# A change to a kernel

A Trainium2 kernel in raw Bass. Each change is traced through the code before it is run; then its result is given, and at the end why.

## The inputs

From the reference program:

~~~python
D_MODEL = 1024
BATCH = 1
SEQ = 512
DEPTH = 2
GRID_W = 64
Q_BLOCK = 128
ROPE_THETA = 10000.0
EPS = 1e-6
GQA_HEADS = 8
GQA_KV_HEADS = 2
GQA_GROUP = GQA_HEADS // GQA_KV_HEADS
GQA_HEAD_DIM = 64
GQA_WIDTH = GQA_HEADS * GQA_HEAD_DIM
GQA_KV_WIDTH = GQA_KV_HEADS * GQA_HEAD_DIM
MLA_HEADS = 8
MLA_Q_RANK = 256
MLA_KV_RANK = 128
MLA_NOPE_DIM = 64
MLA_ROPE_DIM = 32
MLA_V_DIM = 64
MLA_QK_DIM = MLA_NOPE_DIM + MLA_ROPE_DIM
MLA_WIDTH = MLA_HEADS * MLA_V_DIM
MIX_WIDTH = GQA_WIDTH + MLA_WIDTH
IN_SIZES = (GQA_WIDTH, GQA_KV_WIDTH, GQA_KV_WIDTH, MLA_Q_RANK, MLA_KV_RANK + MLA_ROPE_DIM)
IN_WIDTH = sum(IN_SIZES)
IN_OFFSETS = tuple(int(v) for v in np.cumsum(IN_SIZES)[:-1])
MEM_TOKENS = 256
MEM_HEADS = 4
MEM_HEAD_DIM = 128
MEM_WIDTH = MEM_HEADS * MEM_HEAD_DIM
N_EXPERTS = 16
EXPERT_FF = 512
EC_CAPACITY_FACTOR = 2
CHUNK = 64
D_MIX = D_MODEL
A_WIDTH = D_MIX // 4
A_HEADS = 4
A_HEAD_DIM = A_WIDTH // A_HEADS
A_BLOCK = 128
POOL_WINDOWS = (2, 4, 8, 16)
def setup_inputs(seed=0):
    out = dict(first_inputs(seed))
    for name, value in second_inputs(seed + 1).items():
        if name != "x":
            out[name + "_2"] = value
    return out
def setup_inputs(seed=0):
    import zlib
    import numpy as np
    out = dict(_drawn_inputs(seed))
    spreads = {}
    factors = {'ln_mem': 7.04, 'ln_mem_kv': 4.555, 'a_vnorm_g_2': 4.468, 'conv_b_2': 2.714}
    for name, (base, spread) in spreads.items():
        noise = np.random.default_rng([zlib.crc32(name.encode()), seed]).standard_normal(out[name].shape)
        drawn = base * np.exp(spread * noise) if base else spread * noise
        out[name] = __import__('jax').numpy.asarray(drawn.astype(out[name].dtype))
    for name, factor in factors.items():
        out[name] = (out[name] * factor).astype(out[name].dtype)
    return out
~~~

## The kernel

This version passes the check below. Parts that the changes do not touch are left out, as marked.

~~~python
from contextlib import ExitStack
import concourse.bass as bass
from concourse import mybir
F32 = mybir.dt.float32
F32R = mybir.dt.float32r
ALU = mybir.AluOpType
ACT = mybir.ActivationFunctionType
AX = mybir.AxisListType
EPS = 1e-6
KB = 1024
NT = 4
D = 1024
NSTAGE = 6
NW = 3
# ... lines 15 to 32 left out
    def mark(self, *keys):
        self.n += self.step
        for k in keys:
            self.val[k] = self.n
        return self.sem, self.step
    def point(self, *key):
        self.val[key] = self.n
    def at(self, *key):
        assert not self.strict or key in self.val, key
        return self.sem, self.val.get(key, 0)
# ... lines 43 to 47 left out
    def wait_ge(self, sem, value):
        if self.seen.get(id(sem), 0) < value:
            self.eng.wait_ge(sem, value)
            self.seen[id(sem)] = value
# ... lines 52 to 70 left out
class Order:
# ... lines 72 to 81 left out
    def do(self, *step):
        self.steps.append(step)
# ... lines 84 to 88 left out
    def drop(self, u):
        b = self.banks[u[0]]
        assert b["held"] and b["n"] - 1 == u[1]
        self.turn += 1
        b["held"], b["since"] = False, self.turn
# ... lines 94 to 103 left out
    def load(self, after=None):
        i = self.loaded
        if i >= min(NCH, self.limit):
            return
        self.loaded += 1
        self.do("load", i, after)
# ... lines 110 to 117 left out
    def do_split(self):
        i = self.split
        if i in ROUTE:
            return False
        if i >= min(NCH, self.limit) or (i >= NW and i - NW not in self.rel):
            return False
        while self.loaded <= i:
            self.load()
        self.split += 1
        self.do("whi", i)
        if self.held is None:
            self.do("wlo", i)
        else:
            self.held.append(i)
        self.load()
        return True
# ... lines 134 to 151 left out
    def fm(self, src, ns, N=512):
# ... lines 153 to 159 left out
    def tm(self, src, K, ntile, out, before={}):
        us = [self.take() for _ in range(ntile)]
# ... lines 162 to 173 left out
    def feat(self, s, ntile, k):
        us = [self.take() for _ in range(4)]
# ... lines 176 to 178 left out
    def om(self, src, K, h, out, before={}):
        us = [self.take() for _ in range(4)]
        for c in range(K // 2):
# ... lines 182 to 184 left out
            for j in range(4):
# ... lines 186 to 188 left out
                self.do("om", i, us[j], src, c, j, last, j == 3)
                if last:
                    out(4 * h + j, us[j], ("om", i, j))
            self.rel.add(i)
    def residual(self, ns):
        def go(f, u, key):
            self.do("add", (ns,), f, u, key)
            self.drop(u)
            self.prep(ns, f)
        return go
    def prep(self, ns, f):
        self.do("prep", ns, f)
        if SRC[ns][0] == "moe":
            return
        if f:
            self.do("low", ns, f - 1)
# ... lines 205 to 217 stand in the diff
            self.do("nturn", ns, u, part)
            self.drop(u)
    def head(self, ns, s, scaled=True):
# ... lines 221 to 230 stand in the diff
            two.append(self.fm(s, None))
        self.scale(ns, third)
        if scaled:
            for i, u in two:
                self.do("rs", ns, i, u, 128)
        return two
# ... lines 237 to 332 left out
        ns = 3 * l
# ... lines 334 to 441 left out
        ns = 3 * l + 1
# ... lines 443 to 521 left out
    def moe(self, l):
# ... lines 523 to 550 left out
        parts = [(m, half) for m in range(NT) for half in range(2)]
# ... lines 552 to 670 left out
    def mixer2(self, l):
        s = ("mix2", l)
        self.do("point", "mixer2", l)
        ns = 6 + 2 * l
# ... lines 675 to 679 left out
        def parts():
            for n in range(8):
                if self.yf[n] and not self.yt[n] and self.pairs > n // 2 - (n > 5):
                    self.do("part", l, n)
                    self.yt[n] = True
# ... lines 685 to 794 left out
    def ffn(self, l):
        s = ("ffn", l)
        ns = 7 + 2 * l
# ... lines 798 to 828 left out
        def turn(m):
            for half in range(2):
                u = self.take()
                self.do("xt", m, half, u)
                self.drop(u)
        self.do("fg_load", l)
        def close(h):
# ... lines 836 to 842 stand in the diff
        self.tm(("inner", l), 22, NT, close(0), {2 * m + 2: lambda m=m: turn(m) for m in range(NT)})
        self.tm(("inner", l), 22, NT, close(1))
# ... lines 845 to 866 stand in the diff
            self.moe(l)
        for l in range(2):
            self.mixer2(l)
            self.ffn(l)
# ... lines 871 to 873 left out
def acts_of(hi, lo, n):
    return [(hi[:, k, :], lo[:, k, :]) for k in range(n)]
def f(ap):
    return ap.bitcast(F32)
class Layout:
    def __init__(self, nc, ps, dram):
        self.ps, self.dram = ps, dram
        n = [0]
        def at(name, off, shape, dt=F32):
            n[0] += 1
            return nc.alloc_sbuf_tensor_at(f"{name}_{n[0]}", shape, dt, offset=B0 + off)
        def A(name, off, shape, dt=F32):
            return at(name, OA + off, shape, dt)
        def T(name, off, shape, dt=F32):
            return at(name, OT + off, shape, dt)
        self.x = at("x", OX, [128, 8, 512])
# ... lines 890 to 895 stand in the diff
        self.mcs = at("mcs", OC + 1408 + 4 * KB, [128, 512])
        oc = OC + 1408 + 6 * KB
        self.vecs = at("vecs", oc, [128, NV])
        oc += NV * 4 + (-NV * 4) % 32
        self.st = at("st", oc, [128, 256])
# ... lines 901 to 919 left out
        self.xt = at("xt", OH, [128, NT, D])
# ... lines 921 to 924 left out
        self.one = c0[:, C_ONE:C_ONE + 1]
# ... lines 926 to 928 left out
        self.whi = [at(f"whi{i}", OWH + 4 * KB * i, [128, 1024], F32R) for i in range(NW)]
        self.wlo = [at(f"wlo{i}", OWL + 4 * KB * i, [128, 1024], F32R) for i in range(NW)]
# ... lines 931 to 1022 left out
        self.fg = T("fg", 0, [128, D])
        h8 = acts_of(self.hTh, self.hTl, 8)
        self.acts = {}
# ... lines 1026 to 1064 left out
SRC = {0: ("mix", 0), 1: ("mem", 0), 2: ("moe", 0), 3: ("mix", 1), 4: ("mem", 1), 5: ("moe", 1), 6: ("mix2", 0),
# ... lines 1066 to 1075 left out
def vec1(M, l, n, k=0):
    c = l * NV1 + V1[n][0] + k
    return M.vecs[:, c:c + 1]
def vec2(M, l, n, k=0):
# ... lines 1080 to 1086 left out
def pe_program(eng, S, M, steps):
# ... lines 1088 to 1094 left out
    def warm(o, n):
        for _ in range(n):
            pe.matmul(o[:, 0:128], M.ident, M.ident, start=True, stop=True)
    def operand(src, k):
        s, l = src
        q.wait_ge(*S.act.at("hi", src, k))
        if s == "y" and k < 4:
            q.wait_ge(*S.pool.at("lo", src, k))
        else:
            q.wait_ge(*S.dve.at("lo", src, k))
        return M.acts[src][k]
    q.wait_ge(*S.c0.at("c0"))
    for name, *a in steps:
        if name == "point":
            S.pe.point("point", *a)
        elif name == "feat":
            (s, l), us, ntile, k0 = a
            for m in range(ntile):
                q.wait_ge(*S.dve.at("mj", l, m))
                for k, u in enumerate(us, k0):
# ... lines 1115 to 1119 left out
        elif name == "x_turn":
            us, = a
            for m in range(NT):
                q.wait_ge(*S.x_in[m].at("x_in"))
                for k, u in enumerate(us):
                    t = pe.transpose(M.ps[u[0]][:, m * 128:(m + 1) * 128], M.xn[:, m, k * 128:(k + 1) * 128], M.ident)
                    if m == NT - 1:
                        t.then_inc(*S.pe.mark(("x_turn", k)))
# ... lines 1128 to 1144 stand in the diff
            k, u = a
            if k == 0:
                claim(u)
            q.wait_ge(*S.act.at("nsq", 6, k))
            for m in range(NT):
# ... lines 1150 to 1152 left out
        elif name == "nstat":
            ns, u = a
            o = claim(u)
            q.wait_ge(*S.pool.at("nacc", ns, 6 if SRC[ns][0] == "moe" else 7))
            parts = [M.nacc]
            if SRC[ns][0] == "moe":
                q.wait_ge(*S.act.at("nsq", ns, 7))
                parts.append(M.nsq[1])
            for m in range(NT):
                for i, x in enumerate(parts):
                    t = pe.matmul(o[:, m:m + 1], x[:, m * 128:(m + 1) * 128], M.one, start=i == 0, stop=i == len(parts) - 1)
            t.then_inc(*S.pe.mark(("nstat", ns)))
        elif name == "nturn":
# ... lines 1166 to 1170 left out
            else:
                q.wait_ge(*S.pool.at("npow", ns))
# ... lines 1173 to 1176 left out
        elif name == "fm":
            i, u, src, N = a
            q.wait_ge(*S.whi.at("w", i))
            q.wait_ge(*S.wlo.at("w", i))
            o = claim(u)[:, 0:N]
            wh, wl = M.whi[i % NW], M.wlo[i % NW]
            for k in range(8):
                h, lo = wh[:, k * 128:(k + 1) * 128], wl[:, k * 128:(k + 1) * 128]
                ah, al = operand(src, k)
# ... lines 1186 to 1189 left out
        elif name == "route":
            l, i, u = a
            o = claim(u)
            q.wait_ge(*S.wlo.at("w", i))
# ... lines 1194 to 1198 left out
        elif name == "om":
            i, u, src, c, j, last, lastj = a
            q.wait_ge(*S.whi.at("w", i))
            q.wait_ge(*S.wlo.at("w", i))
# ... lines 1203 to 1205 left out
            for kk in range(2):
                r = slice(kk * 512 + 128 * j, kk * 512 + 128 * j + 128)
                h, lo = M.whi[i % NW][:, r], M.wlo[i % NW][:, r]
                ah, al = operand(src, 2 * c + kk)
# ... lines 1210 to 1218 left out
        elif name == "tm":
            i, u, src, c, m, last, lastm = a
            q.wait_ge(*S.whi.at("w", i))
            q.wait_ge(*S.wlo.at("w", i))
# ... lines 1223 to 1225 left out
            for kk in range(2):
                h, lo = (w[i % NW][:, kk * 512:(kk + 1) * 512] for w in (M.whi, M.wlo))
                ah, al = (y[:, m * 128:(m + 1) * 128] for y in operand(src, 2 * c + kk))
# ... lines 1229 to 1247 left out
        elif name == "turned":
# ... lines 1249 to 1252 left out
            if rb is None:
                q.wait_ge(*S.pool.at("pow", l, tile))
# ... lines 1255 to 1269 left out
        elif name == "mq":
            l, h, u, i0, i1 = a
            o = claim(u)[:, :]
            for k, i in enumerate((i0, i1)):
                q.wait_ge(*S.whi.at("w", i))
                q.wait_ge(*S.wlo.at("w", i))
                ah, al = M.cqh[:, k, :], M.cql[:, k, :]
                q.wait_ge(*S.act.at("hi", ("cq", l), k))
                q.wait_ge(*S.dve.at("lo", ("cq", l), k))
# ... lines 1279 to 1283 left out
        elif name == "mk":
            l, p, u, i = a
            o = claim(u)[:, :]
            q.wait_ge(*S.whi.at("w", i))
            q.wait_ge(*S.wlo.at("w", i))
            q.wait_ge(*S.act.at("hi", ("ck", l), 0))
            q.wait_ge(*S.dve.at("lo", ("ck", l), 0))
# ... lines 1291 to 1295 left out
        elif name == "vm":
            l, m, u, i = a
            o = claim(u)[:, :]
            ah, al = (y[:, 0, m * 128:(m + 1) * 128] for y in (M.ckh, M.ckl))
            h, lo = (w[i % NW][:, 512:1024] for w in (M.whi, M.wlo))
# ... lines 1301 to 1442 left out
        elif name == "xt":
# ... lines 1444 to 1448 left out
            t.then_inc(*S.pe.mark(("xt", m, half)))
# ... lines 1450 to 1587 left out
def act_program(eng, S, M, steps):
    q, ac = Queue(eng), eng
    def copy(o, i, *keys, f=ACT.Copy, **kw):
        return ac.activation(o, i, f, **kw).then_inc(*S.act.mark(*keys))
    for name, *a in steps:
        if name == "point":
# ... lines 1594 to 1604 stand in the diff
                q.wait_ge(*S.pe.at("x_turn", k))
                copy(M.x[:, k, :], M.ps[u[0]][:, :], ("x", 0, k), ("free",) + u)
        elif name == "prep":
            ns, k = a
# ... lines 1609 to 1615 stand in the diff
        elif name == "nturn":
            ns, u, part = a
            q.wait_ge(*S.pe.at("nturn", ns, part))
            copy((M.R0 if part else M.R[ns])[:, :], M.ps[u[0]][:, :], ("R", ns, part), ("free",) + u)
        elif name == "whi":
            i, = a
            q.wait_ge(*S.stage[i % NSTAGE].at("load", i))
# ... lines 1623 to 1626 left out
            ac.activation(M.whi[i % NW][:, :], M.stage[i % NSTAGE][:, :], ACT.Copy).then_inc(*S.whi.mark(("w", i)))
        elif name == "wroute":
            S.whi.point("w", a[1])
        elif name == "whi_half":
            l, i, h = a
            c = slice(512 * h, 512 * h + 512)
            q.wait_ge(*S.stage[i % NSTAGE].at("load", i))
            q.wait_ge(*S.pe.at("w", i - NW))
            ac.activation(M.whi[i % NW][:, c], M.stage[i % NSTAGE][:, c], ACT.Copy).then_inc(*S.whi.mark(("w", i, h), ("w", i)))
        elif name == "feat":
            (s, l), us, ntile, k0 = a
            N = ntile * 128
# ... lines 1639 to 1641 left out
            for k, u in enumerate(us, k0):
                q.wait_ge(*S.pe.at("feat", s, l, k))
                copy(M.acts[s, l][k][0][:, 0:N], M.ps[u[0]][:, 0:N], ("hi", (s, l), k), scale=gain(M, s, l, k))
        elif name == "close":
            m, h, u, i = a
            q.wait_ge(*S.dve.at("close", m, h))
            b = M.ps[u[0]]
# ... lines 1649 to 1654 stand in the diff
            copy(M.xt[:, m, half * 512:half * 512 + 512], M.ps[u[0]][:, :], ("xt", m, half), ("free",) + u)
        elif name == "proj":
            l, tile, u, i = a
            s = SLOT[tile]
            q.wait_ge(*S.dve.at("rs", i))
# ... lines 1660 to 1664 left out
            copy(M.sq[s][:, :], M.ps[u[0]][:, :], ("proj", l, tile), ("free",) + u, f=ACT.Square)
        elif name == "lat":
            l, t, u = a
            for i, tile in enumerate(STAT[t][0]):
                q.wait_ge(*S.dve.at("lat", l, t, i))
                hi = (M.cqh if t == "cq" else M.ckh)[:, i, :]
                copy(hi, M.tmp[i][:, :], ("hi", (t, l), i))
# ... lines 1672 to 1675 left out
        elif name == "head_hi":
# ... lines 1677 to 1681 left out
            else:
                copy(M.qs[2 * int(tile[1]) + g][r, :], M.raw[SLOT[tile]][r, :], ("qh", l, tile, g), ("heads", l, tile, g),
                     scale=64 ** -0.5)
# ... lines 1685 to 1736 left out
        elif name == "mscores":
# ... lines 1738 to 1742 left out
            for i in range(2):
                copy(M.Pr["mem"][d % 2][:, i, :], M.ps[u[0]][:, i * 256:(i + 1) * 256], ("mexp", l, d), ("free",) + u,
                     f=ACT.Exp, bias=M.st[:, c + i:c + 1 + i],
                     accum_out=M.st[:, c + 4 + i:c + 5 + i])
# ... lines 1747 to 1784 left out
        elif name == "mem_rows":
            l, = a
            for m in range(2):
                q.wait_ge(*S.mem_in[m].at("mem", l))
                ac.activation(M.mj[:, m, :], M.mx[:, m, :], ACT.Square, scale=1.0 / 32.0,
                              accum_out=M.st[:, 12 + m:13 + m]).then_inc(*S.act.mark(("mj", l, m)))
# ... lines 1791 to 1819 left out
        elif name == "xstore":
# ... lines 1821 to 1823 left out
            ac.dma_start(M.dram["xrow"][l][m * 128:(m + 1) * 128, :], M.xtk[:, m, :]).then_inc(*S.xrow[m].mark(("xrow", l)))
        elif name == "xg":
            l, = a
            q.wait_ge(*S.pe.at("nstat", 3 * l + 2))
# ... lines 1828 to 1830 left out
        elif name == "gx":
# ... lines 1832 to 1834 left out
            for k in range(2):
                q.wait_ge(*S.pe.at("gx", l, 1))
                copy(M.xin[:, k, :], M.ps[u[0]][:, k * 128:(k + 1) * 128], *((("gx", l), ("free",) + u) if k else ()),
                     scale=M.gperm[:, 8 * l + k:8 * l + k + 1])
# ... lines 1839 to 1863 left out
        elif name == "yout":
# ... lines 1865 to 1869 left out
            copy(M.Yh[:, h * 512:(h + 1) * 512], M.ps[u[0]][:, :], ("Yh", l, j, h),
                 scale=M.st[:, 160 + j:161 + j])
# ... lines 1872 to 1936 left out
        elif name == "conv":
# ... lines 1938 to 1942 left out
            if j > 1:
                q.wait_ge(*S.dve.at("lo", ("inner", l), j - 2))
            q.wait_ge(*S.dve.at("rs", i))
            copy(M.t3[s + c][:, :], M.ps[u[0]][:, :], ("conv", l, j, c), f=ACT.Identity, bias=vec2(M, l, "conv_b", t),
                 scale=vec2(M, l, "conv_w", 88 + t))
        elif name == "taps":
            l, j, c, u = a
            if c == 0:
                s = 3 * (j % 2)
                q.wait_ge(*S.dve.at("conv", l, j, 0))
                copy(M.t3[s + 2][:, :], M.t3[s][:, :], ("tanh_f", l, j), f=ACT.Tanh, scale=0.5)
        elif name == "inner":
            l, j = a
            q.wait_ge(*S.dve.at("gated", l, j))
            copy(M.inh[:, j, :], M.t3[3 * (j % 2)][:, :], ("hi", ("inner", l), j))
def pool_program(eng, S, M, steps):
    q, gp = Queue(eng), eng
    def after_own():
        if S.pool.n:
            q.wait_ge(S.pool.sem, S.pool.n)
# ... lines 1963 to 1985 stand in the diff
                q.wait_ge(*S.act.at("nsq", ns, 0))
# ... lines 1987 to 1992 stand in the diff
            power(M.st[:, 0:4], 4, ("npow", ns))
        elif name == "nstat6":
            for part, c in ((0, 0), (1, 4)):
                q.wait_ge(*S.dve.at("nstat6", part))
                power(M.st[:, c:c + 4], 4, ("npow6", part))
        elif name == "stat":
# ... lines 1999 to 2001 left out
            power(M.st[:, col:col + NT * n], NT * n, ("pow", l, tile))
        elif name == "att_out":
            kind, l, p, u = a
            if kind == "mem" or p == 7:
                continue
# ... lines 2007 to 2010 left out
            gp.tensor_tensor(M.osq[OSQ[p]][:, :], o, o, ALU.mult).then_inc(*S.pool.mark(("osq", l, p)))
        elif name == "osq_add":
# ... lines 2013 to 2015 left out
            gp.tensor_tensor(x, x, M.osq[OSQ[p]][:, :], ALU.add).then_inc(*S.pool.mark(("osq_add", l, p)))
# ... lines 2017 to 2020 left out
        elif name == "head_rot":
# ... lines 2022 to 2027 left out
            gp.tensor_tensor(M.tmp[3][:, :], M.raw[SLOT[tile]][:, :], M.cosg[:, :], ALU.mult).then_inc(
                *S.pool.mark(("head_cos", l, tile)))
        elif name == "y":
            l, g, j, u = a
            if g == 0:
                q.wait_ge(*S.act.at("hi", ("y", l), j))
                after_own()
                gp.tensor_tensor(M.ygl[:, j, :], M.tmp[j % 2][:, :], f(M.ygh[:, j, :]), ALU.subtract).then_inc(
                    *S.pool.mark(("lo", ("y", l), j)))
        elif name == "mem_rows":
            l, = a
            for m in range(2):
# ... lines 2040 to 2042 left out
                gp.tensor_scalar(c, c, EPS, None, ALU.add).then_inc(*S.pool.mark())
                power(c, 1, ("mem_scale", l, m))
        elif name == "softmax0":
# ... lines 2046 to 2048 left out
            gp.memset(M.ones[:, :], 1.0).then_inc(*S.pool.mark(("ones", l)))
        elif name == "fetch":
# ... lines 2051 to 2057 left out
            gp.indirect_dma_start(M.xr[:, :], None, M.dram["xrow"][l][:, :],
                                  bass.IndirectOffsetOnAxis(M.idx[:, j:j + 1], 0)).then_inc(
                *S.xr.mark(("xr", l, j)))
        elif name == "m2_zero":
            l, = a
            q.wait_ge(*S.pe.at("nturn", 6 + 2 * l, int(l == 0)))
            for t in M.xb + M.ps2:
                after_own()
                gp.memset(t[:, 0:16], 0.0).then_inc(*S.pool.mark(("edges", l)))
# ... lines 2067 to 2069 left out
            gp.memset(M.sg[64:128, :, 0:64], 0.0).then_inc(*S.pool.mark(("sg_zero", l)))
        elif name == "g_stat":
            l, u = a
            q.wait_ge(*S.dve.at("g_stat", l))
            power(M.st[:, 16:20], 4, ("g_pow", l))
        elif name == "r_stat":
            l, p, u = a
            q.wait_ge(*S.dve.at("r_stat", l, p))
            power(M.st[:, 32:40], 8, ("pow", l, "r%d" % p))
def sp_program(eng, S, M, steps):
    q, sp = Queue(eng), eng
    for name, *a in steps:
# ... lines 2082 to 2087 stand in the diff
                q.wait_ge(*S.whi.at("w", i - NSTAGE))
                q.wait_ge(*S.wlo.at("w", i - NSTAGE))
            if after:
                q.wait_ge(*S.pe.at("e", *after[1:]))
            sp.dma_start(M.stage[i % NSTAGE][:, :], M.dram["wpk"][i]).then_inc(*S.stage[i % NSTAGE].mark(("load", i)))
        elif name == "start2":
            for i, t in enumerate((M.cosg, M.sing, M.mcs)):
                sp.dma_start(t[:, :], M.dram["rope1"][i]).then_inc(*S.rope.mark(("rope", 0)))
            sp.dma_start(M.lng[:, :], M.dram["fing"][0, 0:1, :].rearrange("a (k p) -> p (a k)", p=128),
                         allow_slow_non_contiguous=True).then_inc(
                *S.fing.mark(("fing", 0)))
        elif name == "mem_load":
            l, = a
            all_before(q, S, "attended", l)
            for m in range(2):
                sp.dma_start(M.mx[:, m, :], M.dram["mem"][m * 128:(m + 1) * 128, :]).then_inc(
                    *S.mem_in[m].mark(("mem", l)))
            if l == 0:
                for i in range(2):
                    c = i * NV1 + V1["ln_ffn"][0]
                    for half in range(2):
                        for k in range(2):
                            r, col = slice(64 * half, 64 * half + 64), 8 * i + k
# ... lines 2111 to 2119 left out
        elif name == "head_swap":
# ... lines 2121 to 2125 left out
            for r, o in QUARTERS:
                sp.dma_start(M.sq[s][r, :], M.raw[s][o, :]).then_inc(*S.swap[i % 2].mark(("head", l, tile)))
        elif name == "key_dup":
# ... lines 2129 to 2132 left out
            for t in (M.kh, M.kl):
                sp.dma_start(f(t[g][o, :]), f(t[g][r, :])).then_inc(*S.dup[g].mark(("dup", l)))
        elif name == "swap2":
# ... lines 2136 to 2140 left out
            for r, o in QUARTERS:
                sp.dma_start(M.rt[n % 2][r, :], x[o, :]).then_inc(*S.swap[n % 2].mark(("qk", l, n)))
        elif name == "early":
            l, = a
            all_before(q, S, "memory", l)
            for i in (0, 1, 2, 9, 10, 11, 12):
                sp.dma_start(M.slots[l][i][:, :], M.expert(l, i)).then_inc(*S.slot[i].mark(("e", l, i)))
        elif name == "eload":
# ... lines 2149 to 2158 left out
            elif after[0] == "split":
                q.wait_ge(*S.whi.at("w", after[1]))
                q.wait_ge(*S.wlo.at("w", after[1]))
# ... lines 2162 to 2166 left out
            sp.dma_start(M.slots[l][s][:, :], M.expert(l, i)).then_inc(*S.slot[s].mark(("e", l, i)))
        elif name == "rope_load":
            l, = a
            q.wait_ge(*S.pe.at("e", l, 171))
            for i, t in enumerate((M.cosg, M.sing)):
                sp.dma_start(t[:, :], M.dram[("rope1", "rope2")[l]][i]).then_inc(*S.rope.mark(("rope", l + 1)))
        elif name == "m2_load":
            l, = a
            all_before(q, S, "mixer2", l)
            s = M.dram["sgu"]
            sp.dma_start(M.sg[:, :, :], s[l, :, 0:512].rearrange("p (h t) -> p h t", h=4)).then_inc(
                *S.sgu[0].mark(("sgu", l)))
            sp.dma_start(M.bias[:, :, :], s[l, :, 512:768].rearrange("p (h t) -> p h t", h=2)).then_inc(
                *S.sgu[1].mark(("sgu", l)))
            sp.dma_start(M.bw[:, :, :], s[l, :, 768:1024].rearrange("p (h t) -> p h t", h=2)).then_inc(
                *S.sgu[2].mark(("sgu", l)))
            sp.dma_start(M.icnt[:, :, :], M.dram["pool"][:, 0:1024].rearrange("p (h t) -> p h t", h=2)).then_inc(
                *S.pool_in.mark(("pool", l)))
            sp.dma_start(M.dt[:, :, :], M.dram["dtab"]).then_inc(*S.dtab.mark(("dtab", l)))
        elif name == "fg_load":
            q.wait_ge(*S.act.at("hi", ("inner", 1), 21))
            q.wait_ge(*S.dve.at("lo", ("inner", 1), 21))
# ... lines 2189 to 2196 stand in the diff
def dve_program(eng, S, M, steps):
    q, ve = Queue(eng), eng
    def tt(o, a, b, op, *keys):
        ve.tensor_tensor(o, a, b, op).then_inc(*S.dve.mark(*keys))
    def stt(o, a, s, b, op0, op1, *keys):
        ve.scalar_tensor_tensor(out=o, in0=a, scalar=s, in1=b, op0=op0, op1=op1).then_inc(*S.dve.mark(*keys))
    def ts(o, a, s1, op0, *keys, s2=None, op1=None):
        if op1 is None:
            ve.tensor_scalar(o, a, s1, None, op0).then_inc(*S.dve.mark(*keys))
        else:
            ve.tensor_scalar(o, a, s1, s2, op0, op1).then_inc(*S.dve.mark(*keys))
    def after_own():
        q.wait_ge(S.dve.sem, S.dve.n)
    def signed_sines():
        for r, o in QUARTERS[0::2]:
            ts(M.sing[r, :], M.sing[r, :], -1.0, ALU.mult)
        after_own()
    def mshare(l, d):
        c = 64 + 8 * (d % 4)
        q.wait_ge(*S.act.at("mexp", l, d))
        ve.reciprocal(M.st[:, c + 6:c + 8], M.st[:, c + 4:c + 6]).then_inc(*S.dve.mark())
        after_own()
        for i in range(2):
# ... lines 2220 to 2229 stand in the diff
                q.wait_ge(*S.pe.at("x_turn", k))
                ve.tensor_copy(M.x[:, k, :], M.ps[u[0]][:, :]).then_inc(*S.dve.mark(("x", 0, k), ("free",) + u))
        elif name == "low":
# ... lines 2233 to 2238 stand in the diff
        elif name == "rs":
            ns, i, u, rows = a
            b = M.ps[u[0]][0:rows, :]
            q.wait_ge(*S.pe.at("fm", i))
            q.wait_ge(*S.act.at("R", ns, 0))
            tt(b, b, M.R[ns][0:rows, :], ALU.mult, ("rs", i))
        elif name == "nstat":
            ns, u = a
            q.wait_ge(*S.pe.at("nstat", ns))
            ts(M.st[:, 0:4], M.ps[u[0]][:, 0:4], 1.0 / 1024, ALU.mult, ("nstat", ns), ("free",) + u, s2=EPS, op1=ALU.add)
        elif name == "nstat6":
            u, = a
            two = M.ps[u[0]][:, 0:8].rearrange("p (m n) -> p m n", n=2)
            q.wait_ge(*S.pe.at("nacc", 6, 7))
            ts(M.st[:, 0:4], two[:, :, 0], 1.0 / 1024, ALU.mult, ("nstat6", 0), s2=EPS, op1=ALU.add)
            q.wait_ge(*S.pool.at("npow6", 0))
            tt(M.st[:, 4:8], M.st[:, 0:4], M.st[:, 0:4], ALU.mult)
            after_own()
            tt(M.st[:, 4:8], M.st[:, 4:8], two[:, :, 1], ALU.mult, ("free",) + u)
            after_own()
            ts(M.st[:, 4:8], M.st[:, 4:8], 1.0 / 1024, ALU.mult, ("nstat6", 1), s2=EPS, op1=ALU.add)
            q.wait_ge(*S.pool.at("npow6", 1))
            tt(M.st[:, 8:12], M.st[:, 0:4], M.st[:, 4:8], ALU.mult, ("rows6",))
        elif name == "lng":
            q.wait_ge(*S.fing.at("fing", 0))
# ... lines 2264 to 2269 left out
        elif name == "wlo":
            i, = a
            q.wait_ge(*S.whi.at("w", i))
            q.wait_ge(*S.stage[i % NSTAGE].at("load", i))
# ... lines 2274 to 2277 left out
            ve.tensor_tensor(M.wlo[i % NW][:, :], M.stage[i % NSTAGE][:, :], f(M.whi[i % NW][:, :]),
                             ALU.subtract).then_inc(*S.wlo.mark(("w", i)))
        elif name == "wroute":
            l, i = a
            q.wait_ge(*S.stage[i % NSTAGE].at("load", i))
            q.wait_ge(*S.pe.at("w", i - NW))
            c = l * NV1 + V1["ln_ffn"][0]
            ve.tensor_tensor(M.wrt[i % NW][:, :].rearrange("p (k e) -> p k e", k=8),
                             M.stage[i % NSTAGE][:, :].rearrange("p (k e) -> p k e", k=8)[:, :, 0:32],
                             M.vecs[:, c:c + 8].unsqueeze(2).to_broadcast([128, 8, 32]),
                             ALU.mult).then_inc(*S.wlo.mark(("w", i)))
        elif name == "wlo_half":
            l, i, h = a
            c = slice(512 * h, 512 * h + 512)
            q.wait_ge(*S.whi.at("w", i, h))
            ve.tensor_tensor(M.wlo[i % NW][:, c], M.stage[i % NSTAGE][:, c], f(M.whi[i % NW][:, c]),
                             ALU.subtract).then_inc(*S.wlo.mark(("w", i, h), ("w", i)))
        elif name == "feat":
            (s, l), us, ntile, k0 = a
            N = ntile * 128
            for k, u in enumerate(us, k0):
                hi, lo = M.acts[s, l][k]
                q.wait_ge(*S.act.at("hi", (s, l), k))
# ... lines 2301 to 2313 left out
        elif name == "close":
            m, h, u, i = a
            q.wait_ge(*S.pe.at("tm", i, m))
            q.wait_ge(*S.act.at("xt", m, h))
            o = M.xt[:, m, h * 512:(h + 1) * 512]
            tt(o, o, M.ps[u[0]][:, :], ALU.add, ("close", m, h))
        elif name == "lnf":
# ... lines 2321 to 2323 left out
            q.wait_ge(*S.dve.at("lo", ("mix2", 0), k))
# ... lines 2325 to 2338 left out
        elif name == "rows":
            l, tile, rb, past = a
            col, n = COL[tile]
            q.wait_ge(*S.pool.at("pow", l, tile))
# ... lines 2343 to 2348 left out
        elif name == "lat":
# ... lines 2350 to 2352 left out
            for i, tile in enumerate(tiles):
                q.wait_ge(*S.act.at("raw", l, tile))
                if t == "ck":
                    q.wait_ge(*S.act.at("hi", ("cq", l), 0))
                    q.wait_ge(*S.dve.at("lo", ("cq", l), 0))
# ... lines 2358 to 2362 left out
                hi, lo = (y[:, i, :] for y in ((M.cqh, M.cql) if t == "cq" else (M.ckh, M.ckl)))
                q.wait_ge(*S.act.at("hi", (t, l), i))
# ... lines 2365 to 2458 left out
        elif name == "att_out":
# ... lines 2460 to 2465 left out
            if kind == "mem":
                q.wait_ge(*S.act.at("hi", ("mo", l), p))
                tt(M.mol[:, p, :], M.ps[u[0]][:, :], f(M.moh[:, p, :]), ALU.subtract, ("lo", ("mo", l), p), ("free",) + u)
        elif name == "y":
            l, g, j, u = a
            i = 4 * g + j
            if g == 0:
                q.wait_ge(*S.act.at("orow", l))
                rs = M.raw[2][:, :]
                if j < 2:
                    t = ("ck", "cq")[j]
                    q.wait_ge(*S.act.at("hi", (t, l), j))
                    q.wait_ge(*S.dve.at("lo", (t, l), j))
                q.wait_ge(*S.dve.at("krope", l))
            else:
                q.wait_ge(*S.pe.at("turned", l, "o1"))
                rs = M.ps[u[0]][:, :]
                if j < 2:
                    q.wait_ge(*S.pool.at("lo", ("y", l), j + 2))
            if j > 1:
                q.wait_ge(*S.act.at("hi", ("y", l), i - 2))
                q.wait_ge(*(S.dve if g else S.pool).at("lo", ("y", l), i - 2))
# ... lines 2488 to 2492 left out
            if g == 1:
                q.wait_ge(*S.act.at("hi", ("y", l), i))
# ... lines 2495 to 2507 left out
        elif name == "softmax0":
# ... lines 2509 to 2516 left out
            q.wait_ge(*S.pool.at("npow", 3 * l + 2))
# ... lines 2518 to 2528 left out
        elif name == "topk":
            l, u, u2 = a
            q.wait_ge(*S.pe.at("aff_turn", l))
            q.wait_ge(*S.pe.at("nstat", 3 * l + 2))
# ... lines 2533 to 2704 left out
        elif name == "part":
            l, n = a
            x = M.u[:, n, :] if n < 2 else M.xb[n - 2][:, 16:528] if n < 4 else M.g[:, n - 4, :]
            q.wait_ge(*S.act.at("hi", ("y2", l), n))
# ... lines 2709 to 2715 left out
        elif name == "gelu_u":
# ... lines 2717 to 2719 left out
            tt(M.u[:, j, :], M.u[:, j, :], M.v[:, j, :], ALU.mult, ("uv", l, j))
        elif name == "taps":
# ... lines 2722 to 2724 left out
            stt(dst[:, 1:512], b[:, 0:511], vec2(M, l, "conv_w", 44 + t), dst[:, 1:512], ALU.mult, ALU.add)
            after_own()
            stt(dst[:, 2:512], b[:, 0:510], vec2(M, l, "conv_w", t), dst[:, 2:512], ALU.mult, ALU.add,
                ("conv", l, j, c), ("free",) + u)
        elif name == "inner":
# ... lines 2730 to 2733 left out
            stt(cg, th, 1.0, cg, ALU.add, ALU.mult)
            after_own()
            stt(cg, cg, 0.5, cv, ALU.mult, ALU.mult, ("gated", l, j))
        elif name == "inlow":
            l, j = a
            cg = M.t3[3 * (j % 2)][:, :]
# ... lines 2740 to 2751 stand in the diff
        sems = []
        def signal(name, step=1):
            s = Signal(ctx.enter_context(nc.semaphore(name)), step)
            sems.append(s)
            return s
        S = Semaphores(signal)
        ps = [ctx.enter_context(nc.psum_tensor(f"ps{i}", [128, 512], F32)) for i in range(8)]
        M = Layout(nc, ps, dict(x=x_in, mem=mem_in, wpk=wpk, wg=wg, wu=wu, wd=wd, vecs=vecs_in, c0=c0_in, rope1=rope1_in,
                                rope2=rope2_in, dtab=dtab_in, pool=pool_in, sgu=sgu_in, fing=fing_in, out=out,
                                xrow=[nc.dram_tensor(f"xrow{l}", (512, D), F32, kind="Internal").ap() for l in range(2)]))
# ... lines 2762 to 2769 left out
        def _(e):
            pe_program(e, S, M, steps)
        @block.scalar
        def _(e):
            act_program(e, S, M, steps)
        @block.vector
        def _(e):
            dve_program(e, S, M, steps)
        @block.gpsimd
        def _(e):
            pool_program(e, S, M, steps)
        @block.sync
        def _(e):
# ... lines 2783 to 2786 left out
        self.whi, self.wlo = signal("w_high"), signal("w_low")
        self.c0, self.vec = signal("const_in", 16), signal("vecs_in", 16)
        self.x_in = [signal(f"x_in{m}", 16) for m in range(NT)]
# ... lines 2790 to 2795 left out
        self.rope, self.fing, self.dtab = signal("rope_in", 16), signal("fing_in", 16), signal("dtab_in", 16)
# ... lines 2797 to 2846 left out
def kernel(**inputs):
# ... lines 2848 to 2851 left out
    I = {k: np.asarray(v) for k, v in inputs.items()}
# ... lines 2853 to 2889 left out
    def vec(a):
# ... lines 2891 to 2904 left out
    vecs = np.concatenate(vs, axis=1)
# ... lines 2906 to 2915 left out
    fing = np.stack([np.broadcast_to(I[n], (128, 1024)) for n in ("ln_final", "final_g_2")])
    order = dict(x=I["x"][0], mem=I["mem"][0], wpk=wpk, wg=I["w_gate"], wu=I["w_up"], wd=I["w_down"],
                 vecs=vecs, c0=c0, rope1=rope1, rope2=rope2, dtab=dtab, pool=pool, sgu=sgu, fing=fing)
# ... lines 2919 to 2928 left out
~~~

## The check

Each version is built for the chip and then run in the instruction-level simulator with its race detector on. The run must end, and the outputs must be finite and agree with the reference within bounds. A version can fail by a data race, a semaphore race, a deadlock, NaN or inf, wrong values, a read of memory that it has not written, or a refusal by the build. The simulator fills memory that was never written with NaN and refuses most reads of bytes that still belong to an earlier tile.

## Change 1, to the kernel above

~~~diff
--- before.py
+++ after.py
@@ -205,13 +205,13 @@
         if f == 7:
             self.do("low", ns, 7)
     def scale(self, ns, between=lambda: None):
-        if ns != 6:
+        if ns == 6:
+            self.do("nstat6", self.u6)
+            self.drop(self.u6)
+        elif ns:
             u = self.take()
             self.do("nstat", ns, u)
             self.drop(u)
-        else:
-            self.do("nstat6", self.u6)
-            self.drop(self.u6)
         between()
         for part in ((0, 1) if ns == 6 else (0,)):
             u = self.take()
@@ -221,10 +221,12 @@
         two = [(self.chunk(), self.take()) for _ in range(2)]
         if ns == 6:
             self.u6 = self.take()
-        for k in range(8):
-            for i, u in two:
-                self.do("fmk", i, u, s, k)
-            if ns == 6:
+        turns = [(j, k) for k in range(8) for j in range(2)]
+        if ns == 0:
+            turns[1:3] = turns[2], turns[1]
+        for j, k in turns:
+            self.do("fmk", *two[j], s, k)
+            if ns == 6 and j:
                 self.do("pstat", k, self.u6)
         self.rel |= {two[0][0], two[1][0]}
         def third():
@@ -836,7 +838,9 @@
             def go(m, u, i):
                 self.do("close", m, h, u, i)
                 self.drop(u)
-                if h and m:
+                if not h:
+                    self.do("closed", m)
+                elif m:
                     self.do("point", "closing", m - 1)
                     self.do("final", m - 1)
             return go
@@ -845,22 +849,35 @@
         self.do("point", "closing", NT - 1)
         self.do("final", NT - 1)
     def whole(self):
-        self.load()
         self.do("start")
-        for _ in range(NSTAGE - 1):
+        for _ in range(NSTAGE):
             self.load()
         self.do("start2")
-        self.do_split()
         us = [self.take() for _ in range(8)]
         self.do("x_turn", us)
-        for f, u in enumerate(us):
-            self.do("x_copy", f, u)
-            self.drop(u)
-            if f == 1:
-                self.do_split()
-                self.prep(0, 0)
-            if f:
-                self.prep(0, f)
+        def copied(*fs):
+            for f in fs:
+                self.do("x_copy", f, us[f])
+                self.drop(us[f])
+        def parts(*fs):
+            for f in fs:
+                self.do("prep", 0, f)
+                self.do("low", 0, f)
+        for m in range(NT - 1):
+            self.do("x_sq", m)
+        copied(0, 1, 2)
+        parts(0)
+        self.do_split()
+        parts(1)
+        self.do_split()
+        copied(3, 4)
+        parts(2, 3)
+        self.do("x_sq", NT - 1)
+        self.do("nstat0")
+        copied(5, 6)
+        parts(4, 5)
+        copied(7)
+        parts(6, 7)
         for l in range(2):
             self.mixer(l)
             self.memory(l)
@@ -890,6 +907,7 @@
         self.hTh = at("hTh", OH, [128, 8, 512], F32R)
         self.hTl = at("hTl", OH + 16 * KB, [128, 8, 512], F32R)
         self.xn = at("xn", OA, [128, NT, D])
+        self.xsq = A("xsq", 20 * KB, [128, D])
         self.c0 = at("c0", OC, [128, NC0])
         self.cosg = at("cosg", OC + 1408, [128, 512])
         self.sing = at("sing", OC + 1408 + 2 * KB, [128, 512])
@@ -1128,17 +1146,19 @@
         elif name == "fmk":
             i, u, src, k = a
             if k == 0:
-                q.wait_ge(*S.whi.at("w", i))
-                q.wait_ge(*S.wlo.at("w", i))
                 claim(u)
             o = M.ps[u[0]][:, :]
             if (src, k, i) == (("mix", 0), 0, 0):
-                warm(o, 20)
+                warm(o, 8)
             h, lo = (w[i % NW][:, k * 128:(k + 1) * 128] for w in (M.whi, M.wlo))
-            ah, al = operand(src, k)
+            ah, al = M.acts[src][k]
+            q.wait_ge(*S.whi.at("w", i))
+            q.wait_ge(*S.act.at("hi", src, k))
             pe.matmul(o, h, ah, start=k == 0, stop=False)
-            pe.matmul(o, lo, ah, start=False, stop=False)
-            t = pe.matmul(o, h, al, start=False, stop=k == 7)
+            q.wait_ge(*S.dve.at("lo", src, k))
+            pe.matmul(o, h, al, start=False, stop=False)
+            q.wait_ge(*S.wlo.at("w", i))
+            t = pe.matmul(o, lo, ah, start=False, stop=k == 7)
             if k == 7:
                 t.then_inc(*S.pe.mark(("w", i), ("fm", i)))
         elif name == "pstat":
@@ -1594,11 +1614,14 @@
             S.act.point("point", *a)
         elif name == "start":
             ac.dma_start(M.c0[:, :], M.dram["c0"]).then_inc(*S.c0.mark(("c0",)))
-            ac.dma_start(M.vecs[:, :], M.dram["vecs"]).then_inc(*S.vec.mark(("vec",)))
         elif name == "start2":
             q.wait_ge(*S.c0.at("c0"))
             copy(M.st[:, 250:251], M.one, ("table",))
-            q.wait_ge(*S.vec.at("vec"))
+        elif name == "x_sq":
+            m, = a
+            q.wait_ge(*S.x_in[m].at("x_in"))
+            ac.activation(M.xsq[:, :], M.xn[:, m, :], ACT.Square, scale=1.0 / 32.0,
+                          accum_out=M.st[:, m:m + 1]).then_inc(*S.act.mark(("x_sq", m)))
         elif name == "x_copy":
             k, u = a
             if k % 2:
@@ -1609,7 +1632,10 @@
             src = SRC[ns]
             q.wait_ge(*(S.dve if ns or k % 2 == 0 else S.act).at("x", ns, k))
             if src[0] != "moe":
+                q.wait_ge(*S.vec.at("vec"))
                 copy(M.acts[src][k][0], M.x[:, k, :], ("hi", src, k), scale=gain(M, *src, k))
+            if ns == 0:
+                continue
             if k > 1:
                 q.wait_ge(*(S.pe if ns == 6 else S.pool).at("nacc", ns, k - 2 if ns == 6 else max(k - 2, 1)))
             copy(M.nsq[k % 2][:, :], M.x[:, k, :], ("nsq", ns, k), f=ACT.Square)
@@ -1649,6 +1675,12 @@
             ac.activation(b[:, :], M.xt[:, m, h * 512:(h + 1) * 512], ACT.Square, scale=1.0 / 32.0,
                           accum_out=M.st[:, 4 * h + m:4 * h + m + 1]).then_inc(
                 *S.act.mark(("ss", 10, m, h), ("free",) + u))
+        elif name == "final":
+            m, = a
+            q.wait_ge(*S.pool.at("scale", 10, m))
+            q.wait_ge(*S.dve.at("closed", m))
+            q.wait_ge(*S.pe.at("point", "closing", m))
+            copy(M.xn[:, m, 0:512], M.xt[:, m, 0:512], ("final", m), scale=M.st[:, 8 + m:9 + m])
         elif name == "xt":
             m, half, u = a
             q.wait_ge(*S.pe.at("xt", m, half))
@@ -1963,23 +1995,26 @@
     def power(o, n, *keys):
         after_own()
         gp.tensor_tensor(o, o, M.mhalf[:, 0:n], ALU.pow).then_inc(*S.pool.mark(*keys))
-    def row_scale(ns, m):
-        o = M.st[:, 8 + m:9 + m]
-        q.wait_ge(*S.act.at("ss", ns, m, 0))
-        q.wait_ge(*S.act.at("ss", ns, m, 1))
-        after_own()
-        gp.tensor_scalar(o, M.st[:, m:m + 1], EPS, M.st[:, 4 + m:5 + m], ALU.add, ALU.add).then_inc(*S.pool.mark())
-        power(o, 1, ("scale", ns, m))
     q.wait_ge(*S.c0.at("c0"))
     q.wait_ge(*S.vec.at("vec"))
     for name, *a in steps:
         if name == "point":
             S.pool.point("point", *a)
+        elif name == "closed":
+            m, = a
+            o = M.st[:, m:m + 1]
+            q.wait_ge(*S.act.at("ss", 10, m, 0))
+            after_own()
+            gp.tensor_scalar(o, o, EPS, None, ALU.add).then_inc(*S.pool.mark(("closed", m)))
         elif name == "final":
-            row_scale(10, a[0])
+            m, = a
+            q.wait_ge(*S.act.at("ss", 10, m, 1))
+            q.wait_ge(*S.pool.at("closed", m))
+            after_own()
+            gp.tensor_scalar(M.st[:, 8 + m:9 + m], M.st[:, 4 + m:5 + m], M.st[:, m:m + 1], -0.5, ALU.add, ALU.pow).then_inc(*S.pool.mark(("scale", 10, m)))
         elif name == "prep":
             ns, k = a
-            if ns == 6 or k == 0 or k == 7 and SRC[ns][0] == "moe":
+            if ns in (0, 6) or k == 0 or k == 7 and SRC[ns][0] == "moe":
                 continue
             q.wait_ge(*S.act.at("nsq", ns, k))
             if k == 1:
@@ -1987,6 +2022,9 @@
             after_own()
             gp.tensor_tensor(M.nacc[:, :], (M.nsq[0] if k == 1 else M.nacc)[:, :], M.nsq[k % 2][:, :], ALU.add).then_inc(
                 *S.pool.mark(("nacc", ns, k)))
+        elif name == "nstat0":
+            q.wait_ge(*S.dve.at("nstat", 0))
+            power(M.st[:, 0:4], 4, ("npow", 0))
         elif name == "nstat":
             ns, u = a
             q.wait_ge(*S.dve.at("nstat", ns))
@@ -2082,6 +2120,7 @@
         if name == "start":
             for m in range(NT):
                 sp.dma_start(M.xn[:, m, :], M.dram["x"][m * 128:(m + 1) * 128, :]).then_inc(*S.x_in[m].mark(("x_in",)))
+            sp.dma_start(M.vecs[:, :], M.dram["vecs"]).then_inc(*S.vec.mark(("vec",)))
         elif name == "load":
             i, after = a
             if i >= NSTAGE:
@@ -2189,8 +2228,10 @@
             sp.dma_start(M.fg[:, :], M.dram["fing"][1]).then_inc(*S.fing.mark(("fing", 1)))
         elif name == "final":
             m, = a
-            q.wait_ge(*S.dve.at("final", m))
-            sp.dma_start(M.dram["out"][m * 128:(m + 1) * 128, :], M.xn[:, m, :]).then_inc(*S.out[m].mark(("out",)))
+            for h, done in enumerate((S.act, S.dve)):
+                c = slice(512 * h, 512 * h + 512)
+                q.wait_ge(*done.at("final", m))
+                sp.dma_start(M.dram["out"][m * 128:(m + 1) * 128, c], M.xn[:, m, c]).then_inc(*S.out[m].mark(("out",)))
         elif name == "end":
             for m in range(NT):
                 q.wait_ge(*S.out[m].at("out"))
@@ -2220,10 +2261,12 @@
             P = M.Pr["mem"][d % 2][:, i, :]
             ts(P, P, M.st[:, c + 6 + i:c + 7 + i], ALU.mult, ("mshare", l, d))
     q.wait_ge(*S.c0.at("c0"))
-    q.wait_ge(*S.vec.at("vec"))
     for name, *a in steps:
         if name == "point":
             S.dve.point("point", *a)
+        elif name == "nstat0":
+            q.wait_ge(*S.act.at("x_sq", NT - 1))
+            ts(M.st[:, 0:4], M.st[:, 0:4], EPS, ALU.add, ("nstat", 0))
         elif name == "x_copy":
             k, u = a
             if k % 2 == 0:
@@ -2233,6 +2276,7 @@
             ns, k = a
             src = SRC[ns]
             hi, lo = M.acts[src][k]
+            q.wait_ge(*S.vec.at("vec"))
             q.wait_ge(*S.act.at("hi", src, k))
             q.wait_ge(*(S.dve if ns or k % 2 == 0 else S.act).at("x", ns, k))
             stt(lo, M.x[:, k, :], gain(M, *src, k), f(hi), ALU.mult, ALU.subtract, ("lo", src, k))
@@ -2740,12 +2784,18 @@
             q.wait_ge(*S.dve.at("gated", l, j))
             q.wait_ge(*S.act.at("hi", ("inner", l), j))
             tt(M.inl[:, j, :], cg, f(M.inh[:, j, :]), ALU.subtract, ("lo", ("inner", l), j))
+        elif name == "closed":
+            m, = a
+            o = M.xt[:, m, 0:512]
+            q.wait_ge(*S.act.at("ss", 10, m, 0))
+            q.wait_ge(*S.fing.at("fing", 1))
+            tt(o, o, M.fg[:, 0:512], ALU.mult, ("closed", m))
         elif name == "final":
             m, = a
             q.wait_ge(*S.pool.at("scale", 10, m))
-            q.wait_ge(*S.fing.at("fing", 1))
             q.wait_ge(*S.pe.at("point", "closing", m))
-            stt(M.xn[:, m, :], M.xt[:, m, :], M.st[:, 8 + m:9 + m], M.fg[:, :], ALU.mult, ALU.mult, ("final", m))
+            stt(M.xn[:, m, 512:1024], M.xt[:, m, 512:1024], M.st[:, 8 + m:9 + m], M.fg[:, 512:1024], ALU.mult, ALU.mult,
+                ("final", m))
 def build(nc, x_in, mem_in, wpk, wg, wu, wd, vecs_in, c0_in, rope1_in, rope2_in, dtab_in, pool_in, sgu_in,
           fing_in, out):
     with ExitStack() as ctx:
~~~

### Trace

1. Hunks in order.
- `scale`: ns 0 emits no `nstat` and takes no bank for it; ns 6 unchanged.
- `head`: the fmk list becomes `turns`, with a swap for ns 0.
- `close`/`go`: new step `closed` for h 0.
- `whole`: six loads after `start`; new order of copies, preps and splits; new steps `x_sq` and `nstat0`.
- Layout: `xsq` at OA+20 KB, 4 KB per partition.
- PE `fmk`: separate waits, reordered products, 8 warm matmuls.
- ACT: the vecs DMA leaves, and `x_sq`, a vec wait in `prep` and `final` come in.
- Pool: `row_scale` is split into `closed` and `final`; `nstat0`.
- SP: vecs DMA; two output DMAs per m.
- DVE: the vec wait moves to `low`; `nstat0`, `closed` and a half-width `final`.

2. `turns`. It starts (0,0),(1,0),(0,1),(1,1),(0,2). For ns 0, `turns[1:3] = turns[2], turns[1]` gives (0,0),(0,1),(1,0),(1,1), then the old order up to (0,7),(1,7). Each j keeps k ascending, so `claim` and `start` happen at k 0 and `stop` at k 7. The two groups sit in two banks from `take`, so neither start clears the other's bits. For ns 6, `pstat` follows (1,k), as before.

3. `fmk` waits. Does any product read early? h·ah follows whi and act hi; h·al follows dve lo; lo·ah follows wlo. All four are reached before their operand is used. `operand` chose Pool's lo only for `s == "y"`; the `fmk` sources come through `head(ns, s)`, whose lo is made by the `low` step on DVE. The stop flag moves to the new last product. The 8 warm matmuls touch `M.ident`, covered by PE's c0 wait, and a bank already claimed; the real start matmul then overwrites it.

4. Startup order, checked for deadlock. PE: `x_turn` waits only for x_in. ACT: x_sq 0,1,2; x_copy 1; prep 0; whi 0; prep 1; whi 1; x_copy 3; prep 2,3; x_sq 3; x_copy 5; prep 4,5; x_copy 7; prep 6,7. DVE: x_copy 0,2; low 0; wlo 0; low 1; wlo 1; x_copy 4; low 2,3; nstat0; x_copy 6; low 4,5; low 6,7. prep 0 needs DVE x 0, first on DVE. low 1 needs ACT x 1 and hi 1, both ahead. prep 4 needs DVE x 4, which sits before nstat0; nstat0 needs x_sq 3, which ACT reaches after prep 2,3 and those need only x 2 and x 3. prep 6 needs DVE x 6, after low 2,3 and nstat0, all already satisfiable. No cycle.

5. Loads and splits. Six loads (0 to 5) fill NSTAGE 6 without a wait. Each `do_split` then loads 6 and 7, which wait for whi and wlo 0 and 1. SP blocks there, but the x and vecs DMAs and loads 0 to 5 precede those. Drops still go 0 to 7, so bank bookkeeping matches the previous order.

6. Who guards vecs after the move? The DMA is on SP and marks `vec` once, 16. ACT's first gain read is prep 0, behind the new wait. DVE's is low 0, behind its own. Pool keeps its wait at the top. Later readers on ACT and DVE stand behind these in their queues. The PE code printed reads no vecs. The marker now belongs to the program traced last, yet x_in is already marked by SP and awaited by PE under the same `at` assertion, so such marks are resolved.

7. Statistics of layer 0. Square with scale 1/32 sums x²/1024 over a row of 1024: the mean square. `accum_out` fills st[:, 0:4], one column per m. DVE waits for x_sq 3, and ACT, strict FIFO by the Trainium skill's ScalarE queue entry, has finished the earlier ones by the cumulative count. DVE adds EPS, marking ("nstat", 0); Pool waits for that and raises to -0.5, marking ("npow", 0), the key PE's `nturn` waits for. Nothing is left waiting on nacc or nsq for ns 0: ACT and Pool both skip, and PE `nstat` is not emitted.

8. `xsq` is written four times by one engine and never read. Could the four collide? They are in one FIFO stream with the same address order, and no other engine touches the bytes meanwhile. How the simulator's detector treats same-engine overwrites the Trainium skill does not say; the values are unused. xn fills OA+0 to 16 KB, so 20 to 24 KB does not overlap it. Could a later A tile overwrite xn or xsq under ACT's reads? Mixer tiles hold results of the projections. These follow PE `fm`, which waits for hi 7, after x_sq 3 on ACT. Offsets of the other A tiles are left out, but that order covers non-ACT writers derived from fm.

9. Ending, half 0, for m 0 to 3. DVE adds PSUM into xt; ACT squares xt and marks ss(10,m,0); DVE `closed` waits for ss before multiplying xt in place by fg[:, 0:512], so the square sees the unscaled row. Does the early fing wait hang? `fg_load` was emitted before both `tm` calls and needs inner 21 on ACT and DVE, made before the tm work; SP then issues it with no dependence on `closed`. fing reaches 32.

10. Pool `closed` adds EPS to st[m] after ss half 0. `final` waits for ss half 1 and its own earlier step, then computes (st[4+m] + st[m])^-0.5 into st[8+m]. One scalar is a [P,1] fp32 operand and the other an immediate. The old call also mixed an immediate and a pointer, with `ALU.pow` already used on Pool in tensor_tensor. That pow is accepted as op1 here is not shown by any line, a small risk. EPS enters once.

11. ACT `final` waits for scale, DVE closed and the PE point, then writes xn[m, 0:512] = xt·fg·rs. DVE writes 512:1024 with its own fg half. Is inner memory under xn still being read? PE readers are covered by the closing point on both engines. DVE readers precede `closed` on DVE's queue. DVE's dropped fing wait was met earlier in `closed`.

12. Output. SP waits for ACT's final for half 0 and DVE's for half 1. Each DMA adds 16 to out[m]; the end waits for the mark's total, 32. The Trainium skill's DMA page warns about shared semaphores when an intermediate count is used; only the full sum is awaited here. ACT's final(m-1) comes after close(m); its scale needs ss(m-1,1), already issued. No cycle.

13. Weighing. No step found a fault. The riskiest new access is the in-place multiply of xt by `closed` while ACT squares it; `q.wait_ge(*S.act.at("ss", 10, m, 0))` closes it. Residual doubts are the scalar pow on Pool and the unguarded repeats into xsq. The forecast is that the version passes.

Verdict before the run: it passes the check (chance of passing: 80 in 100).

### Result

The version was refused by the build.

~~~text
AssertionError: tensor_scalar on nc.gpsimd: op0=add and op1=pow must each be one of bypass, add, subtract, mult, max, min, is_equal, is_gt, is_ge, is_le, is_lt, the Pool engine's TENSOR_SCALAR op set (neuron-cc: NCC_IXCG966 "Instruction engine check failed (Pool)"; a bit-vector op pair is a Vector-engine-only form there, NCC_IBIR766). not_equal and the bit-vector ops run on nc.vector.tensor_scalar; divide, pow, mod and abs_max on neither engine's tensor_scalar
  line 2976, in kernel: build(nc, *args)
  line 2828, in build: @block.gpsimd
  line 2830, in _: pool_program(e, S, M, steps)
  line 2014, in pool_program: gp.tensor_scalar(M.st[:, 8 + m:9 + m], M.st[:, 4 + m:5 + m], M.st[:, m:m + 1], -0.5, ALU.add, ALU.pow).then_inc(*S.pool.mark(("scale", 10, m)))
~~~

## Trying a fix

The message says that a `tensor_scalar` on Pool may use only ops from a short list, and that `op1=pow` is not in it. The refused call is the one in Pool's `final`: it adds `M.st[:, m:m + 1]` to `M.st[:, 4 + m:5 + m]` and raises the sum to -0.5 as its second op. The change set this off. The old `row_scale` added twice, with two allowed ops, and left the power to `power`, whose `tensor_tensor` with `M.mhalf` other Pool steps also use. Step 10 named the risk but took it for small. A repair can supply the sum as an allowed Pool op and the power through `power`, with `("scale", 10, m)` marked only on the power. EPS already entered in `closed`, so one `tensor_tensor` add is enough. The other changed Pool `tensor_scalar`, in `closed`, uses only `ALU.add` and may stay.

~~~diff
--- before.py
+++ after.py
@@ -2012,5 +2012,7 @@
             q.wait_ge(*S.pool.at("closed", m))
             after_own()
-            gp.tensor_scalar(M.st[:, 8 + m:9 + m], M.st[:, 4 + m:5 + m], M.st[:, m:m + 1], -0.5, ALU.add, ALU.pow).then_inc(*S.pool.mark(("scale", 10, m)))
+            o = M.st[:, 8 + m:9 + m]
+            gp.tensor_tensor(o, M.st[:, 4 + m:5 + m], M.st[:, m:m + 1], ALU.add).then_inc(*S.pool.mark())
+            power(o, 1, ("scale", 10, m))
         elif name == "prep":
             ns, k = a
~~~

The add and the power now take forms that Pool already runs in this kernel. The add marks a count without a key, `power` waits for it through `after_own`, and ACT and DVE wait for the later count that carries `("scale", 10, m)`, so neither reads the bare sum. The remaining risk is a fault that the refused build hid: the repeated writes to `xsq`, or an overlap of the early statistics with tiles whose offsets are left out. Chance of passing: 83 in 100.

The patched version failed with a data race.

~~~text
RaceCondition: Single-core race (core 0)
WRITE(xsq_5_53) without proper synchronization with prior op WRITE(xsq_5_53) which is Activation instruction #3, but this WRITE is only synchronized with Activation instructions through #0.
Prior Instruction I-11925 : ACT Activation wait:S[x_in0]>=16 out=[dt.float32@xsq_5_53_set:[[1024, 128], [1, 1024]], dt.float32@st_11_59_set:[[256, 128], [1, 1]]] in=[dt.float32@xn_4_52_set:[[4096, 128], [1, 1024]], 0, 0.03125, 0] func=ActivationFunctionType.Square  update:S[act_done]++1
Current Instruction I-11927 : ACT Activation wait:S[x_in1]>=16 out=[dt.float32@xsq_5_53_set:[[1024, 128], [1, 1024]], dt.float32@st_11_59_set+1:[[256, 128], [1, 1]]] in=[dt.float32@xn_4_52_set+1024:[[4096, 128], [1, 1024]], 0, 0.03125, 0] func=ActivationFunctionType.Square  update:S[act_done]++1
~~~

### A second try, on top of the first

The first fault is gone: the build takes Pool's `final`, and a data race that the refusal hid now shows. The message puts both writes on ACT and on the same tile `xsq`. The prior one, I-11925, waits for `x_in0` and is Activation instruction #3; the current one, I-11927, waits for `x_in1` and is synchronized with Activation only through #0. They are `x_sq` for m 0 and m 1, whose squares both fill `M.xsq[:, :]`; only their `accum_out` columns differ. The step waits for the input DMA alone, and ACT's own stream does not count as an order. Step 8 took it for enough. A repair can make each square wait for the previous one's completion. The mark `("x_sq", m - 1)` exists already, so one wait serves every later m, while separate tiles would need space whose use lies in left-out lines.

~~~diff
--- before.py
+++ after.py
@@ -1621,4 +1621,6 @@
             m, = a
             q.wait_ge(*S.x_in[m].at("x_in"))
+            if m:
+                q.wait_ge(*S.act.at("x_sq", m - 1))
             ac.activation(M.xsq[:, :], M.xn[:, m, :], ACT.Square, scale=1.0 / 32.0,
                           accum_out=M.st[:, m:m + 1]).then_inc(*S.act.mark(("x_sq", m)))
~~~

Every square after the first now starts behind the completion of the one before, so the three repeated writes to `xsq` are ordered. The awaited mark comes earlier in ACT's own stream, so no deadlock can follow, and no count changes. Later writers over these bytes likely follow PE's `fm`, which comes after hi 7 and so after `x_sq` 3. What remains is another hidden race, at the start or in the split ending. Chance of passing: 80 in 100.

The patched version passed the check.

The run confirms that both faults are gone for the check: the build takes the add followed by `power`, and the detector accepts the ordered squares. The patched version was not run on a chip. Nothing reads `xsq`, so the added wait orders writes of unused bytes. It changes no value that the kernel uses and only quiets the check; the refusal of the build is cured by the first try. Given up are the single fused Pool instruction and any overlap between neighbouring squares. The second try's remark on space for separate tiles rests on left-out lines.

## Why change 1 failed

The deciding rule comes from the builder's message: each op of a Pool `tensor_scalar` must belong to that instruction's own set. Before the change, `row_scale` kept to `ALU.add, ALU.add` and left the power to `tensor_tensor`, an instruction that the build had accepted with `ALU.pow`.

The second rule comes from the race report. Two ACT writes to the same bytes need a wait or an explicit drain to order them; program order on ACT does not satisfy the detector, even where the values are never read. This does not hold of every engine: the successive matmuls of `fmk` into one bank have no wait for one another's completion, and the check passes them. The old kernel had no `xsq`. It squared into `M.nsq[k % 2]`, and from k 2 on it first waited for a `nacc` mark.

On a chip. The build refuses this version, so no program exists and nothing reaches a chip.

The trace in hindsight. Step 10 reached the failing instruction and let it go: "That pow is accepted as op1 here is not shown by any line, a small risk." It leaned on "`ALU.pow` already used on Pool in tensor_tensor", which is another instruction. The printed code gave a warning: `row_scale` handed the power to `power`, which reads a constant tile `M.mhalf` where an immediate would have been simpler. That detour suggested a limit, though it did not state the op set; the message does.

Step 8 found the second fault's place and let it pass on "They are in one FIFO stream with the same address order". The first try's run refused exactly that, and the patched version passes with one wait more.

Step 13 ranked the in-place multiply of xt as the riskiest access and left the two places that the runs refused as "Residual doubts". Step 2's "The two groups sit in two banks from `take`" rests on `take`, whose lines are not printed.

To carry over. For each Pool `tensor_scalar` that a change writes, check both ALU ops against the op set of that instruction on that engine. An op accepted in `tensor_tensor` on Pool, as pow is here, is not thereby accepted in `tensor_scalar`. When ACT instructions overwrite a scratch tile, see that a wait or an explicit drain orders each overwrite after the one before, directly or through another engine, even if nobody reads the tile; the detector asks for such an order.
